# A change to a kernel

A Trainium2 kernel in raw Bass. Each change is traced through the code before it is run; then its result is given, and at the end why.

## The inputs

From the reference program:

~~~python
D_MODEL = 1024
BATCH = 1
SEQ = 256
DEPTH = 1
HEAD_DIM = 64
MOBA_HEADS = 8
NSA_HEADS = 8
NSA_GROUPS = 2
NSA_HPG = NSA_HEADS // NSA_GROUPS
N_HEADS_TOTAL = MOBA_HEADS + NSA_HEADS
MOBA_WIDTH = MOBA_HEADS * HEAD_DIM
NSA_WIDTH = NSA_HEADS * HEAD_DIM
NSA_KV_WIDTH = NSA_GROUPS * HEAD_DIM
MOBA_BLOCK = 256
MOBA_TOPK = 3
CMP_LEN = 32
CMP_STRIDE = 16
CMP_HIDDEN = 256
SEL_BLOCK = 64
SEL_TOPN = 16
WINDOW = 512
NUM_BUCKETS = 32
MAX_DISTANCE = 1024
Q_CHUNK = 64
EPS = 1e-6
NEG = -1e30
BIG = 1e30
SPLIT_SIZES = (MOBA_WIDTH, MOBA_WIDTH, MOBA_WIDTH, MOBA_WIDTH, NSA_WIDTH, NSA_KV_WIDTH, NSA_KV_WIDTH, NSA_KV_WIDTH, NSA_KV_WIDTH, NSA_KV_WIDTH, NSA_KV_WIDTH, 3 * NSA_HEADS, NSA_WIDTH, 2 * D_MODEL)
IN_WIDTH = sum(SPLIT_SIZES)
DEPTH_2 = 2
GRID_W = 64
CTX_LEN = 256
N_Q_HEADS = 8
N_KV_HEADS = 2
ATTN_WIDTH = N_Q_HEADS * HEAD_DIM
KV_WIDTH = 2 * N_KV_HEADS * HEAD_DIM
CONV_CH = D_MODEL - ATTN_WIDTH
CONF_K = 31
ROPE_AXIS_DIM = HEAD_DIM // 2
Q_BLOCK = 128
def setup_inputs(seed=0):
    out = dict(first_inputs(seed))
    for name, value in second_inputs(seed + 1).items():
        if name != "x":
            out[name + "_2"] = value
    for name, value in third_inputs(seed + 2).items():
        if name != "x":
            out[name + "_3"] = value
    return out
def setup_inputs(seed=0):
    import zlib
    import numpy as np
    out = dict(_drawn_inputs(seed))
    spreads = {}
    factors = {'q_norm_a': 2.928,
     'k_norm_a': 3.3,
     'q_norm_b': 4.051,
     'k_norm_cmp': 5.12,
     'k_norm_sel': 4.935,
     'k_norm_win': 4.574,
     'cmp_pos_k': 5.923,
     'cmp_pos_v': 2.68,
     'ev_q_g_2': 8.0,
     'ev_k_g_2': 8.0,
     'ev_ln_b_2': 4.265,
     'mem_norm_3': 8.0,
     'gla_gate_b_3': 3.329,
     'gla_out_norm_3': 13.427,
     'mem_qk_norm_3': 8.0,
     'conv_b_3': 2.91}
    for name, (base, spread) in spreads.items():
        noise = np.random.default_rng([zlib.crc32(name.encode()), seed]).standard_normal(out[name].shape)
        drawn = base * np.exp(spread * noise) if base else spread * noise
        out[name] = jnp.asarray(drawn.astype(out[name].dtype))
    for name, factor in factors.items():
        out[name] = (out[name] * factor).astype(out[name].dtype)
    return out
~~~

## The kernel

This version passes the check below. Parts that the changes do not touch are left out, as marked.

~~~python
from contextlib import ExitStack
import itertools
import math
import numpy as np
import concourse.bass as bass
from concourse import mybir
F32 = mybir.dt.float32
ALU = mybir.AluOpType
ACT = mybir.ActivationFunctionType
AX = mybir.AxisListType
D = 1024
S = 256
P = 128
HD = 64
# ... lines 15 to 19 left out
CAPACITY = 32
FF3 = 2816
FF_TILES = FF3 // P
# ... lines 23 to 35 left out
def constants():
    parts = {}
# ... lines 38 to 52 left out
    row, col = (t // 64).astype(np.float32), (t % 64).astype(np.float32)
# ... lines 54 to 57 left out
    parts["iota"] = np.tile(1 + np.arange(CAPACITY)[None], (P, 1))
    at, where = 0, {}
# ... lines 60 to 89 left out
    at, out = 0, {}
# ... lines 91 to 94 left out
COL_AT, N_COLS = offsets(COLS)
# ... lines 96 to 105 left out
ROW_AT = [offsets(t) for t in ROWS]
# ... lines 107 to 122 left out
class Steps:
    def __init__(self, sem, planned):
        self.sem, self.planned, self.n, self.at = sem, planned, 0, {}
    def signals(self, *names):
        self.n += 1
        for name in names:
            assert name not in self.at, name
            self.at[name] = self.n
        return self.sem, 1
    def after(self, name):
        return self.sem, self.planned[name] if self.planned is not None else 1
    def latest(self):
        return self.sem, self.n
# ... lines 136 to 143 left out
def weight_chunks(A):
    chunks = {}
    def chunk(name, kt, n, *pieces):
# ... lines 147 to 152 left out
        for _ in range(n):
# ... lines 154 to 209 left out
def program(nc, A, out, planned):
# ... lines 211 to 216 left out
        n, _, _, pieces = chunks[name]
# ... lines 218 to 220 left out
    with ctx:
        def sb(name, shape, dt=F32):
# ... lines 223 to 227 left out
        xn = sb("xn", [P, 2, D])
        hT = sb("hT", [P, 8, S])
# ... lines 230 to 244 left out
        bank = [ctx.enter_context(nc.psum_tensor(f"bank{b}", [P, 512], F32)) for b in range(8)]
# ... lines 246 to 257 left out
        def col(name, i=0, n=None):
            at, width = COL_AT[name]
            return cols[:, at + i:at + i + (n or 1)]
        def row(block, name, i=0, n=None, p=P):
            at, width = ROW_AT[block][0][name]
            return rows[0:p, at + i:at + i + (n or width)]
# ... lines 264 to 267 left out
        pe_s, act_s, dve_s, pool_s, sp_s = (Steps(sem(f"{e}_steps"), planned.get(e)) for e in ("pe", "act", "dve", "pool", "sp"))
# ... lines 269 to 275 left out
        def slot(name):
            n, kt, width, _ = chunks[name]
            return ring[:, n % RING, 0:kt * width].rearrange("p (k n) -> p k n", n=width)
        def await_chunk(eng, name):
            eng.wait_ge(landed[chunks[name][0] % RING], landed_at[name])
# ... lines 281 to 288 left out
        def lend(b, *marks):
            freed[b] = marks
# ... lines 291 to 294 left out
        def norm_act(tag, ready):
            a = nc.scalar
            waits(a, *ready)
            a.activation(xn[:, 0, :], x[:, 0, :], ACT.Square, accum_out=stats[:, 0:1]).then_inc(*act_s.signals(f"{tag}.ss0"))
            a.wait_ge(*pool_s.after(f"{tag}.rstd0"))
            a.activation(xn[:, 0, :], x[:, 0, :], ACT.Copy, scale=stats[:, 4:5]).then_inc(*act_s.signals(f"{tag}.xn0"))
        def norm_dve(tag):
            v = nc.vector
            v.wait_ge(*dve_s.latest())
            v.tensor_tensor_reduce(out=xn[:, 1, :], in0=x[:, 1, :], in1=x[:, 1, :], scale=1.0, scalar=0.0,
                                   op0=ALU.mult, op1=ALU.add, accum_out=stats[:, 1:2]).then_inc(*dve_s.signals(f"{tag}.ss"))
            v.wait_ge(*pool_s.after(f"{tag}.rstd"))
            v.tensor_scalar(xn[:, 1, :], x[:, 1, :], stats[:, 5:6], None, ALU.mult).then_inc(*dve_s.signals(f"{tag}.xn1"))
# ... lines 308 to 311 left out
        def squares_dve(tag):
            v = nc.vector
            v.wait_ge(*dve_s.latest())
            v.tensor_tensor_reduce(out=flat_s, in0=x[:, 1, :], in1=x[:, 1, :], scale=1.0, scalar=0.0, op0=ALU.mult, op1=ALU.add,
                                   accum_out=stats[:, 1:2]).then_inc(*dve_s.signals(f"{tag}.ss"))
# ... lines 317 to 339 left out
        def norm_in_place_dve(tag, buf):
            v = nc.vector
            for t in range(2):
                v.wait_ge(*dve_s.latest())
                v.tensor_tensor_reduce(out=s_buf[:, :, :].rearrange("p a b -> p (a b)"), in0=buf[:, t, :], in1=buf[:, t, :], scale=1.0,
                                       scalar=0.0, op0=ALU.mult, op1=ALU.add, accum_out=stats[:, 112 + t:113 + t])\
                    .then_inc(*dve_s.signals(*([f"{tag}.ss"] if t else [])))
            v.wait_ge(*pool_s.after(f"{tag}.rstd"))
            for t in range(2):
                v.tensor_scalar(buf[:, t, :], buf[:, t, :], stats[:, 116 + t:117 + t], None, ALU.mult)\
                    .then_inc(*dve_s.signals(f"{tag}.xn{t}"))
# ... lines 351 to 353 left out
        def head_norm_parts(tag, buf, n_heads, gain, width=HD, scale=None, before=(), scratch_to=None, p=P, tiles=2):
            v = nc.vector
            waits(v, *before)
            sq = (scratch_to if scratch_to is not None else xn)
            n = n_heads * width
            sq = sq[0:p, 0:tiles, 0:n].rearrange("p t (h d) -> p t h d", d=width)
            q = buf.rearrange("p t (h d) -> p t h d", d=width)
            ss = [stats[0:p, 16 + 24 * i:16 + 24 * i + tiles * n_heads].rearrange("p (t h) -> p t h", h=n_heads) for i in range(3)]
            v.tensor_tensor(sq, q, q, ALU.mult).then_inc(*dve_s.signals())
            yield
            v.wait_ge(*dve_s.latest())
            v.tensor_reduce(ss[0], sq, AX.X, ALU.add).then_inc(*dve_s.signals(f"{tag}.ss"))
            yield
            v.wait_ge(*pool_s.after(f"{tag}.rstd"))
            v.tensor_tensor(q, q, ss[2].unsqueeze(3).to_broadcast([p, tiles, n_heads, width]), ALU.mult)\
                .then_inc(*dve_s.signals())
            for t in range(tiles):
                yield
                v.wait_ge(*dve_s.latest())
                g = gain.unsqueeze(1).to_broadcast([p, n_heads, width])
                if scale is None:
                    v.tensor_tensor(q[:, t], q[:, t], g, ALU.mult).then_inc(*dve_s.signals(*([tag] if t == tiles - 1 else [])))
                else:
                    v.scalar_tensor_tensor(out=q[:, t], in0=q[:, t], scalar=scale, in1=g, op0=ALU.mult, op1=ALU.mult)\
                        .then_inc(*dve_s.signals(*([tag] if t == tiles - 1 else [])))
        def rstd_pool(tag, a, b, c, width, by=dve_s, tile=""):
            g = nc.gpsimd
            g.wait_ge(*by.after(f"{tag}.ss{tile}"))
            g.tensor_scalar(b, a, 1.0 / width, EPS, ALU.mult, ALU.add).then_inc(*pool_s.signals())
            g.wait_ge(*pool_s.latest())
            half = constant("minus_half", b.shape[0]).to_broadcast(list(b.shape))
            g.tensor_tensor(c, b, half, ALU.pow).then_inc(*pool_s.signals(f"{tag}.rstd{tile}"))
# ... lines 386 to 390 left out
        def head_norm_pool(tag, n_heads, width=HD, p=P, tiles=2):
            rstd_pool(tag, *[stats[0:p, 16 + 24 * i:16 + 24 * i + tiles * n_heads] for i in range(3)], width)
        def turn_normed_pe(tag, items, norm):
            for t in range(2):
                waits(nc.tensor, normed(norm)[t])
                for i, (src, _, _, _) in enumerate(items):
                    p, b = i // 2, turn_bank(tag, i // 2)
                    if t == 0 and i % 2 == 0:
                        claim(b)
                    at = 256 * (i % 2) + P * t
                    ins = nc.tensor.transpose(bank[b][:, at:at + P], src(t), ident)
# ... lines 402 to 408 stand in the diff
            waits(nc.tensor, *before)
            for i, (src, dst, _, _) in enumerate(items):
                p, b = i // 2, turn_bank(tag, i // 2)
                if i % 2 == 0:
                    claim(b)
                for t in range(tiles):
                    n = dst.shape[0]
                    at = 256 * (i % 2) + P * t
                    ins = nc.tensor.transpose(bank[b][0:n, at:at + tokens], src(t), constant("ident", tokens)[:, 0:tokens])
                if i % 2 or i == len(items) - 1:
                    ins.then_inc(*pe_s.signals(f"{tag}.T{p}"))
                    lend(b, ((act_s, dve_s)[p % 2], f"{tag}.e{p}"))
        def turn_evac(tag, items, parity, before=(), tokens=P, tiles=2):
            eng, steps = ((nc.scalar, act_s), (nc.vector, dve_s))[parity]
            waits(eng, *before)
            for i, (_, dst, scale, shift) in enumerate(items):
                p, b = i // 2, turn_bank(tag, i // 2)
                if p % 2 != parity:
                    continue
                if i % 2 == 0:
                    eng.wait_ge(*pe_s.after(f"{tag}.T{p}"))
                at, n = 256 * (i % 2), dst.shape[0]
                src = bank[b][0:n, at:at + P * (tiles - 1) + tokens]
                if parity == 0:
                    if scale is None:
                        ins = nc.scalar.activation(dst, src, ACT.Copy)
                    elif shift is None:
                        ins = nc.scalar.activation(dst, src, ACT.Copy, scale=scale)
                    else:
                        ins = nc.scalar.activation(dst, src, ACT.Identity, bias=shift, scale=scale)
                elif scale is None:
                    ins = nc.vector.tensor_copy(dst, src)
                elif shift is None:
                    ins = nc.vector.tensor_scalar(dst, src, scale, None, ALU.mult)
                else:
                    ins = nc.vector.tensor_scalar(dst, src, scale, shift, ALU.mult, ALU.add)
                last = i % 2 or i == len(items) - 1
                ins.then_inc(*steps.signals(*([f"{tag}.e{p}"] if last else [])))
        def turned(tag, items):
            n = (len(items) + 1) // 2
            return [((act_s, dve_s)[p % 2], f"{tag}.e{p}") for p in range(max(0, n - 2), n)]
        def feature_items(src, dst, n, scale=None, shift=None):
            return [(lambda t, k=k: src[:, t, P * k:P * k + P], dst[:, k, :], scale(k) if scale else None,
                     shift(k) if shift else None) for k in range(n)]
        def pair_items(src, dst, n, scale=None):
            return feature_items(src, dst, n, (lambda k: scale) if scale is not None else None)
        def twice_dve(tag, src, dst, heads, before=()):
            waits(nc.vector, *before)
            for t in range(src.shape[1]):
                n = src.shape[0]
                for r in range(2):
                    nc.vector.tensor_copy(dst[:, t, 0:heads * P].rearrange("p (h r d) -> p h r d", r=2, d=HD)[:, :, r],
                                          src[:, t].rearrange("p (h d) -> p h d", d=HD))\
# ... lines 462 to 468 stand in the diff
            waits(t_, *before)
            w = slot(chunk)
            n = n or w.shape[2]
            kt = w.shape[1]
# ... lines 473 to 484 stand in the diff
            t_ = nc.tensor
            await_chunk(t_, name)
            waits(t_, *before)
            w = slot(name)
            for t in range(2):
                b = acc_banks(name) + t
# ... lines 491 to 495 left out
                ins.then_inc(*pe_s.signals(f"{name}.acc{t}", *([f"used {name}"] if t else [])))
                lend(b, (by[t], f"{name}.free{t}"))
        def copy_acc(name, dst, tiles, before=(), scale=None):
            for t in tiles:
                eng, steps = ((nc.scalar, act_s), (nc.vector, dve_s))[t]
# ... lines 501 to 507 stand in the diff
                    ins = nc.scalar.activation(d, src, ACT.Copy) if t == 0 else nc.vector.tensor_copy(d, src)
                ins.then_inc(*steps.signals(f"{name}.free{t}"))
        FOUR, THREE, TWO = (4, 5, 2, 3), (4, 5, 2), (4, 2)
        def score_bank(i, scores):
            return bank[scores[i % len(scores)]]
# ... lines 513 to 518 left out
        def attention_pe(tag, units, before=(), also=None, scores=THREE):
# ... lines 520 to 568 left out
        def attention_act(tag, units, before=(), also=None, scores=THREE):
            a = nc.scalar
            waits(a, *before)
            for i in range(len(units) + 3):
                if 2 <= i < len(units) + 2:
                    j, u = i - 2, units[i - 2]
                    a.wait_ge(*pe_s.after(f"{tag}.T{j}"))
                    if j >= 2:
                        a.wait_ge(*pe_s.after(f"{tag}.pv{j - 2}"))
                    kt = -(-u["keys"] // P)
                    n = min(P, u["keys"])
                    a.activation(pT_buf[0:n, j % 2, 0:kt * P], bank[6 + j % 2][0:n, 0:kt * P], ACT.Copy)\
                        .then_inc(*act_s.signals(f"{tag}.pt{j}"))
                if i < len(units):
                    u = units[i]
                    n = u["keys"]
                    a.wait_ge(*dve_s.after(f"{tag}.s{i}"))
                    if i >= 3:
                        a.wait_ge(*pe_s.after(f"{tag}.T{i - 3}"))
                    src = biased(i, n) if u["bias"] is not None else score_bank(i, scores)[:, 0:n]
                    a.activation(exponentials(i, n), src, ACT.Exp, bias=row_min[:, i:i + 1], scale=-1.0,
                                 accum_out=row_sum[:, i:i + 1]).then_inc(*act_s.signals(f"{tag}.p{i}"))
                if also:
                    also(i)
        def attention_dve(tag, units, before=(), also=None, scores=THREE):
# ... lines 594 to 597 left out
            for i in range(len(units) + 3):
# ... lines 599 to 623 left out
                if i >= 3:
                    j, u = i - 3, units[i - 3]
                    f = one_over(j) if u["factor"] is None else weight(j)
                    v.wait_ge(*dve_s.after(f"{tag}.r{j}" if u["factor"] is None else f"{tag}.f{j}"))
                    if u["add"]:
                        v.wait_ge(*dve_s.after(f"{tag}.o{j - 1}" if tag == "diff" else f"{tag}.o{j - 2}"))
# ... lines 630 to 643 left out
        def residual_dve(name, half, gate=None, after=None):
            v = nc.vector
            for t in range(2):
                v.wait_ge(*pe_s.after(f"{name}.acc{t}"))
                src = bank[acc_banks(name) + t][:, 0:512]
                dst = x[:, t, 512 * half:512 * half + 512]
                if gate is not None:
                    tmp = s_buf[:, t, :]
                    v.tensor_tensor(tmp, src, gate[:, 512 * half:512 * half + 512], ALU.mult).then_inc(*dve_s.signals(f"{name}.free{t}"))
                    v.wait_ge(*dve_s.latest())
                    v.tensor_tensor(dst, dst, tmp, ALU.add).then_inc(*dve_s.signals(f"{name}.x{t}"))
                else:
                    v.tensor_tensor(dst, dst, src, ALU.add).then_inc(*dve_s.signals(f"{name}.free{t}", f"{name}.x{t}"))
# ... lines 657 to 719 left out
        def ada_rows_pe(c):
# ... lines 721 to 723 left out
            await_chunk(t_, name)
# ... lines 725 to 732 left out
            ins.then_inc(*pe_s.signals(f"used {name}", *([f"ada.r{l}"] if i == 11 else [])))
# ... lines 734 to 764 left out
        def gm_pe(c, t, k):
            t_ = nc.tensor
            name = f"gm{c}"
            if (t, k) == (0, 0):
                await_chunk(t_, name)
# ... lines 770 to 772 left out
            if k == 7:
                ins.then_inc(*pe_s.signals(f"{name}.acc{t}", *([f"used {name}"] if t else [])))
# ... lines 775 to 867 left out
        def block1_dve():
# ... lines 869 to 875 left out
            def head_norm(name, c0, heads, piece):
                v.wait_ge(*dve_s.latest())
                v.wait_ge(*act_s.after(f"in{piece}.free0"))
                head_norm_dve(name, p1[:, :, c0:c0 + HD * heads], heads, row(0, name), scratch_to=s_buf)
# ... lines 880 to 969 left out
        def block1_pe():
# ... lines 971 to 973 left out
            def project(i, before=()):
                dense_pe(f"in{i}", lambda k: hT[:, k, :], before=before)
# ... lines 976 to 1019 left out
            for dst, at, i in ((bank[7][0:64, 0:64], (0, 64), 0), (bank[7][0:15, 64:128], (0, 15), 1), (bank[7][0:15, 128:192], (32, 47), 1)):
                for j in range(2):
                    c0 = 64 * (2 * i + j)
# ... lines 1023 to 1035 left out
            attention_pe("b1", units1, before=turned("qa", qa_items) + turned("qb", qb_items) + [(dve_s, "cmp.kTc")],
                         also=beside_pe, scores=TWO)
# ... lines 1038 to 1115 left out
        def even_pe():
# ... lines 1117 to 1160 left out
            for i in range(2):
                dense_pe(f"ev_out{i}", lambda k: catT[:, k, :], by=(dve_s, dve_s), before=turned("o2", o_items), late=[(act_s, "ln silu")], late_k=4,
                         beside=beside_out(0) if i else None)
# ... lines 1164 to 1232 left out
        def rope_norm_dve():
# ... lines 1234 to 1238 left out
            ss, rstd = (stats[:, at:at + 16].rearrange("p (t h) -> p t h", h=8) for at in (16, 64))
# ... lines 1240 to 1385 left out
        def beside_out(l):
            tag = f"moe{l}"
            def beside(t, k):
                t_ = nc.tensor
                if t == 0:
                    return
                if k == 0:
                    claim(logits_bank(l), logits_bank(l) + 1, 4, 5)
                    t_.wait_ge(*pool_s.after(f"{tag}.w_r"))
                    for f in range(8):
                        ins = t_.matmul(bank[logits_bank(l) + 1][:, 0:N_EXPERTS], mod[:, l, 3, f, 0:1].to_broadcast([P, P]), w_r[:, f, :],
                                        start=(f == 0), stop=(f == 7))
                    ins.then_inc(*pe_s.signals(f"{tag}.level"))
                    lend(logits_bank(l) + 1, (dve_s, f"{tag}.level"))
                    waits(t_, (dve_s, f"{OUT[l][0]}.x1"))
                    for p in range(2):
                        for i in range(4):
                            ins = t_.transpose(bank[4 + p][:, P * i:P * i + P], expert_tile(i % 2, 2 * p + i // 2), ident)
                        ins.then_inc(*pe_s.signals(f"{tag}.T{p}"))
                        lend(4 + p, (act_s, f"{tag}.e{p}"))
                elif k == 4:
                    claim(6)
                    waits(t_, (dve_s, f"{OUT[l][1]}.x0"))
                    for i in range(4):
                        ins = t_.transpose(bank[6][:, P * i:P * i + P], expert_tile(0, 4 + i), ident)
                    ins.then_inc(*pe_s.signals(f"{tag}.T2"))
                    lend(6, (act_s, f"{tag}.e2"))
                    waits(t_, (act_s, f"{tag}.e1"))
                    for t in range(2):
                        router_pe(l, t, range(4))
# ... lines 1416 to 1436 left out
        def moe_dve(l):
# ... lines 1438 to 1479 left out
            def place_onehot(e0, e1, name):
                shape = [P, e1 - e0, CAPACITY]
# ... lines 1482 to 1484 left out
            def weigh_onehot(e0, e1):
                shape = [P, e1 - e0, CAPACITY]
# ... lines 1487 to 1535 left out
        def moe_act(l):
# ... lines 1537 to 1563 left out
            def serve(i, b):
                done = 2 * i + (N_EXPERTS * l + b)
                used = 12 * i + (96 * l + 6 * b)
                a.wait_ge(moe_used, used + 4)
# ... lines 1568 to 1579 left out
        def mem_kv_act(l, t):
            a = nc.scalar
            waits(a, (pool_s, "nmem.rstd"), (pe_s, f"memkv{l}.acc{t}"))
            a.activation(mkv[l][:, t, :], bank[2 - logits_bank(l) + t][:, :], ACT.Copy, scale=mem_root[:, t:t + 1]).then_inc(*act_s.signals(f"memkv{l}.free{t}"))
# ... lines 1584 to 1590 left out
        def moe_pe(l):
# ... lines 1592 to 1595 left out
            def mem_kv(n):
                name, b = f"memkv{l}", 2 - logits_bank(l)
                for t, i in itertools.islice(mem_steps, n):
                    if i == 0:
                        claim(b + t)
                    if (t, i) == (0, 0):
                        await_chunk(t_, name)
                        waits(t_, *turned(f"hm{l}", hm_items[l]))
                    k = mem_order[t][i]
                    ins = t_.matmul(bank[b + t][:, :], hmT[l][:, k, P * t:P * t + P], slot(name)[:, k, :], start=(i == 0), stop=(i == 7))
                    if i == 7:
                        ins.then_inc(*pe_s.signals(f"{name}.acc{t}", *([f"used {name}"] if t else [])))
# ... lines 1608 to 1642 left out
            for t in range(2):
                waits(t_, (dve_s, f"{tag}.onehot{t}"), (act_s, f"{tag}.xn{t}"))
# ... lines 1645 to 1655 left out
            def serve(i, b):
                done = 2 * i + (N_EXPERTS * l + b)
                opens = isinstance(i, int) and (i, b) == (0, 0)
                def await_part(c):
# ... lines 1660 to 1663 left out
                    if opens:
                        name = f"{tag}_0{PARTS[c]}"
                        await_chunk(t_, name)
# ... lines 1667 to 1730 left out
        def short_pe():
# ... lines 1732 to 1739 left out
            for i in range(2):
                dense_pe(f"sc_out{i}", lambda k: scT[:, k, :], by=(dve_s, dve_s), before=[(dve_s, "sc6.free0")], late=[(dve_s, "sc7.free0")],
                         beside=beside_out(1) if i else None)
        def short_act():
# ... lines 1744 to 1746 left out
            for i in range(8):
# ... lines 1748 to 1752 left out
                nc.scalar.activation(sc_c[i % 2], bank[acc_banks(f"sc{i}")][:, 256:512], ACT.Copy).then_inc(*act_s.signals(f"sc{i}.c"))
        def short_dve():
# ... lines 1755 to 1759 left out
            for i in range(8):
# ... lines 1761 to 1775 left out
                v.tensor_tensor(scT[:, i, :], y, bank[b][:, 0:S], ALU.mult).then_inc(*dve_s.signals(f"sc{i}.free0"))
# ... lines 1777 to 1779 left out
        def final_dve():
            v = nc.vector
            g = row(1, "final_g_2")
            for t in range(2):
                v.wait_ge(*dve_s.latest())
                v.tensor_tensor(xn[:, t, :], x[:, t, :], g, ALU.mult).then_inc(*dve_s.signals())
# ... lines 1786 to 1788 left out
        def final_rows_dve():
            v = nc.vector
            g = row(1, "final_g_2")
            v.wait_ge(*pool_s.after("final.rstd"))
            v.wait_ge(*pe_s.after("ha0.T3"))
# ... lines 1794 to 1796 left out
        def final_act():
# ... lines 1798 to 1801 left out
            for t in range(2):
                a.wait_ge(*act_s.latest())
                a.activation(flat_p, x[:, t, :], ACT.Square, accum_out=stats[:, t:t + 1]).then_inc(*act_s.signals(*(["final.ss"] if t else [])))
        def final_pool():
            g = nc.gpsimd
            half = constant("minus_half").to_broadcast([P, 2])
            g.wait_ge(*act_s.after("final.ss"))
            g.tensor_scalar(stats[:, 8:10], stats[:, 0:2], 1.0 / D, EPS, ALU.mult, ALU.add).then_inc(*pool_s.signals())
            g.wait_ge(*pool_s.latest())
            g.tensor_tensor(stats[:, 6:8], stats[:, 8:10], half, ALU.pow).then_inc(*pool_s.signals("final.rstd"))
# ... lines 1812 to 1817 left out
            g.tensor_tensor(stats[:, 4:6], stats[:, 12:14], half, ALU.pow).then_inc(*pool_s.signals("na0.rstd0", "na0.rstd"))
        MQ = (2304, 2304)
        p3 = [view(0, 2, 2560)] * 2
        mqT = [view(10496, 2, S), view(11808, 2, S)]
        mkT = [view(11008, 2, S), view(12320, 2, S)]
        table3 = view(5120, 6, 384)
        dqT, dkT = view(7424, 6, S), view(8960, 6, S)
# ... lines 1825 to 1831 stand in the diff
                keys = P * (t + 1)
                for m in range(2):
                    diff_units.append(unit(pair(dqT, 2 * h + m, t), pair(dkT, 2 * h + m)[:, 0:keys],
                                           [p3[0][:, k, 1536 + P * h:1536 + P * h + P] for k in range(t + 1)], keys,
                                           p3[0][:, t, P * h:P * h + P], bias=reversed_bias(table3, h, t, keys),
                                           factor=minus_lam if m else None, add=bool(m)))
        mem_units = [[unit(pair(mqT[l], h, t), pair(mkT[l], h), [mkv[l][:, k, 256 + HD * h:256 + HD * h + HD] for k in range(2)], S,
                           p3[l][:, t, MQ[l] + HD * h:MQ[l] + HD * h + HD]) for h0 in (0, 2) for t in range(2) for h in (h0, h0 + 1)] for l in range(2)]
# ... lines 1840 to 1891 left out
        def gla_states_pe():
            t_ = nc.tensor
            waits(t_, (dve_s, "kdec"), (dve_s, "gla2.free1"), (act_s, "gla2.free0"))
# ... lines 1895 to 1903 left out
        def gate_r_pe(steps):
            t_ = nc.tensor
            w = slot("gla3")
            for t, k in steps:
# ... lines 1908 to 1910 left out
                if k == 7:
                    ins.then_inc(*pe_s.signals(f"gla3.acc{t}", *(["used gla3"] if t else [])))
                    lend(6 + t, (act_s, f"silu r{t}"))
        def gla_pe():
            t_ = nc.tensor
            r_steps = list(itertools.product(range(2), range(8)))
            await_chunk(t_, "gla3")
            gate_r_pe(r_steps[0:4])
            claim(0, 1, 2, 3, 4, 5)
            waits(t_, *turned("past", past_items), *turned("future", future_items))
# ... lines 1921 to 1965 left out
        def gla_r4_act():
# ... lines 1967 to 1969 left out
            a.activation(p3[1][:, 0, 2304:2560], src[:, 256:512], ACT.Copy, scale=stats[:, 4:5]).then_inc(*act_s.signals())
            a.activation(p3[1][:, 0, 2048:2304], src[:, 0:256], ACT.Silu, scale=stats[:, 4:5]).then_inc(*act_s.signals("gla4.free0"))
        def gla_r_act():
            a = nc.scalar
            a.wait_ge(*dve_s.after("gla4.free1"))
            a.activation(p3[1][:, 1, 2048:2304], p3[1][:, 1, 2048:2304], ACT.Silu).then_inc(*act_s.signals("silu r4"))
            for t in range(2):
                a.wait_ge(*pe_s.after(f"gla3.acc{t}"))
                a.activation(p3[1][:, t, 1536:2048], bank[6 + t][:, :], ACT.Silu, scale=stats[:, 4 + t:5 + t]).then_inc(*act_s.signals(f"silu r{t}"))
# ... lines 1979 to 1987 left out
        def gla_decay_dve():
# ... lines 1989 to 1994 left out
            waits(v, (act_s, "gla1.free0"))
# ... lines 1996 to 2017 left out
        def gla_dve():
# ... lines 2019 to 2023 left out
            for i in range(2 * NH3 + 1):
# ... lines 2025 to 2036 left out
                if i >= 1:
# ... lines 2038 to 2043 left out
                    v.tensor_tensor_reduce(out=s_buf[:, j % 2, 256:256 + DV], in0=o, in1=o, scale=1.0, scalar=0.0,
                                           op0=ALU.mult, op1=ALU.add, accum_out=gla_ss[0][:, j:j + 1])\
                        .then_inc(*dve_s.signals(*([f"gla norm.ss{t}"] if h == NH3 - 1 else [])))
                next(memory_norm, None)
        def gla_out_parts():
            v = nc.vector
            p = p3[1]
            for j in range(2 * NH3):
                t, h = j // NH3, j % NH3
                o, g = (p[:, t, c + DV * h:c + DV * h + DV] for c in (0, 1536))
                if h == 0:
                    waits(v, (pool_s, f"gla norm.rstd{t}"), (pool_s, f"gains r{t}"))
# ... lines 2056 to 2070 left out
        def down_bank(l, half, t):
            last = acc_banks(f"up{l}_{FF_TILES // 2 - 1}")
# ... lines 2073 to 2075 left out
        def first_up_pe(l):
# ... lines 2077 to 2079 left out
            await_chunk(t_, name)
            w = slot(name)
            claim(b, b + 1)
            waits(t_, (act_s, f"{tag}.e0"), (act_s, f"{tag}.e1"))
# ... lines 2084 to 2094 left out
            t_.wait_ge(*pool_s.after(f"nf{l}.rstd"))
            for t in range(2):
                ins = t_.matmul(bank[4][:, P * t:P * t + P], stats[:, 4 + t:5 + t].to_broadcast([P, P]), ident, start=True, stop=True, skip_group_check=True)
            ins.then_inc(*pe_s.signals(f"{tag}.rstd"))
            lend(4, (dve_s, f"{tag}.rstd"))
            waits(t_, (dve_s, f"{tag}.e2"), (dve_s, f"{tag}.e3"))
            for j in range(4):
                ins = part(j, range(4, 8))
                if j % 2:
                    ins.then_inc(*pe_s.signals(f"{name}.acc{j // 2}", *([f"used {name}"] if j == 3 else [])))
            for t in range(2):
                lend(b + t, (dve_s, f"{name}.free{t}"))
        def ffn_pe(l):
# ... lines 2108 to 2113 left out
            for c in range(6):
                name = f"down{l}_{c}"
                await_chunk(t_, name)
# ... lines 2117 to 2147 left out
        def ffn_dve(l):
# ... lines 2149 to 2154 left out
            v.wait_ge(*pe_s.after(f"hf{l}.rstd"))
            v.tensor_copy(rstd_row, bank[4][:, 0:S]).then_inc(*dve_s.signals(f"hf{l}.rstd"))
            by_token = rstd_row.unsqueeze(1).to_broadcast([P, 2, S])
            for i in range(n + 1):
                if i < n:
                    name = f"up{l}_{i}"
                    for t in range(2):
                        v.wait_ge(*pe_s.after(f"{name}.acc{t}"))
                        v.wait_ge(*dve_s.latest())
                        v.tensor_tensor(up_buf[i % 2][:, 2 * t:2 * t + 2, 2:2 + S], bank[acc_banks(name) + t][:, :].rearrange("p (k s) -> p k s", s=S),
                                        by_token, ALU.mult).then_inc(*dve_s.signals(f"{name}.free{t}"))
# ... lines 2166 to 2184 left out
            for half, t in HALVES:
# ... lines 2186 to 2188 left out
                if (l, half, t) == (0, 0, 1):
                    raw_four_dve("ha1", 1, 5, 0, 4, hT, col("attn_norm_3", 8, 8))
        name3 = (("diff", 5), ("gla", 6))
        diff_ss = [stats[:, at:at + 12] for at in (16, 40, 64)]
        diff_gain = small[:, 384:512]
        def diff_out_pool():
            g = nc.gpsimd
# ... lines 2196 to 2219 stand in the diff
            final_pool()
            g.wait_ge(*dve_s.after("final.x1"))
            g.dma_start(rows[:, 0:ROW_AT[2][1]], A["rows2"].partition_broadcast(P)).then_inc(s_side2["rows2"], 16)
            g.dma_start(table3, bass.AP(scratch.tensor, 16 * 512, [[1, P], [512, 6], [1, 384]])).then_inc(s_side2["bias3"], 16)
            g.dma_start(gate_w, A["gla_gate_w_3"][0]).then_inc(s_side2["gate_w"], 16)
            head_norm_pool("mem q0", 4)
            head_norm_pool("mem k0", 4)
# ... lines 2227 to 2233 stand in the diff
            norm_pool("na1")
            head_norm_pool("mem q1", 4)
            gla_out_pool()
            norm_pool("nf1")
        def piece3(l, i, tile):
            copy_acc(f"{name3[l][0]}{i}", lambda t: p3[l][:, t, 512 * i:512 * i + 512], [tile],
                     before=[(pool_s, f"na{l}.rstd0" if tile == 0 else f"na{l}.rstd")], scale=lambda t: stats[:, 4 + t:5 + t])
        def third_act():
            a = nc.scalar
            final_act()
            piece3(0, 4, 0)
            piece3(0, 0, 0)
# ... lines 2246 to 2258 stand in the diff
            raw_four_act("ha1", 2, 6, 1, 0, hT, col("attn_norm_3", 8, 8))
            piece3(1, 0, 0)
            a.wait_ge(*pe_s.after("gate low"))
            a.activation(glT, bank[4][0:16, 0:S], ACT.Copy).then_inc(*act_s.signals("gate low"))
            piece3(1, 1, 0)
            gla_gate_act()
            piece3(1, 2, 0)
            gla_decay_act()
            gla_r4_act()
            turn_evac("past", past_items, 0)
# ... lines 2269 to 2277 left out
        def third_dve():
# ... lines 2279 to 2283 left out
            def head_norm(tag, buf, heads, gain, *before, **how):
                v.wait_ge(*dve_s.latest())
                head_norm_dve(tag, buf, heads, gain, before=[(act_s, b) for b in before], **how)
            head_norm("mem q0", p3[0][:, :, MQ[0]:MQ[0] + 256], 4, row(2, "mem_qk_norm_3", 0, 64), "diff4.free0")
            piece3(0, 0, 1)
            head_norm("mem k0", mkv[0][:, :, 0:256], 4, row(2, "mem_qk_norm_3", 64, 64), "memkv0.free1")
            piece3(0, 1, 1)
            head_norm("diff q", p3[0][:, :, 0:768], 12, row(2, "diff_qk_norm_3", 0, 64), "diff1.free0")
            for i in range(2):
                lv = [row(2, "diff_lambda_3", 64 * (2 * i + j), 64) for j in range(2)]
# ... lines 2294 to 2301 stand in the diff
            piece3(0, 3, 1)
            v.wait_ge(*act_s.after("lam exps"))
            v.scalar_tensor_tensor(out=minus_lam, in0=stats[:, 123:124], scalar=-0.2, in1=stats[:, 122:123], op0=ALU.add, op1=ALU.subtract)\
                .then_inc(*dve_s.signals())
# ... lines 2306 to 2319 stand in the diff
            raw_four_dve("ha1", 3, 7, 1, 4, hT, col("attn_norm_3", 8, 8))
            piece3(1, 0, 1)
            piece3(1, 1, 1)
            gla_gate_dve()
            piece3(1, 2, 1)
            gla_decay_dve()
            piece3(1, 4, 1)
            turn_evac("past", past_items, 1)
            turn_evac("future", future_items, 1)
# ... lines 2329 to 2339 left out
        def third_pe():
            def project(l, i, before=()):
                dense_pe(f"{name3[l][0]}{i}", lambda k: hT[:, k, :], before=before)
            def out3(l):
                def beside(t, k):
                    tag = f"hf{l}"
                    if (t, k) == (1, 0):
                        for p in range(2):
# ... lines 2348 to 2355 stand in the diff
                def part(t, js):
                    if t or js[0] == SUMS[0]:
                        claim(b + t)
                    for j in js:
                        waits(t_, (act_s, f"ha0.e{SUMS.index(j)}"))
                        for k in (2 * j, 2 * j + 1):
                            ins = t_.matmul(bank[b + t][:, :], hT[:, k, P * t:P * t + P], w[:, k, :], start=(k == 2 * SUMS[0]), stop=(k == 2 * SUMS[3] + 1))
                    return ins
                for n, j in enumerate(SUMS):
                    raw_turn_pe("ha0", n, 4 + j, [(i % 2, 2 * j + i // 2) for i in range(4)], [(dve_s, f"moe1.x{j}")], act_s)
                    if n == 1:
                        await_chunk(t_, name)
# ... lines 2368 to 2370 left out
                part(1, SUMS).then_inc(*pe_s.signals(f"{name}.acc1", f"used {name}"))
                for t in range(2):
                    lend(b + t, ((act_s, dve_s)[t], f"{name}.free{t}"))
            t_ = nc.tensor
            first_third_pe()
            project(0, 0)
# ... lines 2377 to 2387 stand in the diff
                if (t, k) == (0, 4):
                    for i in range(2):
                        raw_turn_pe("ha1", 2 + i, 6 + i, [(1, 4 * i + n) for n in range(4)], [(dve_s, "down0.x11")], (act_s, dve_s)[i])
                elif (t, k) == (1, 0):
                    waits(t_, (act_s, "ha1.e2"), (dve_s, "ha1.e3"))
            dense_pe("gla0", lambda k: hT[:, k, :], before=[(act_s, "ha1.e0"), (dve_s, "ha1.e1")], beside=last_rows)
            gla_low_pe()
            project(1, 1)
# ... lines 2396 to 2408 left out
        def load_plain(sp, name):
            n, kt, width, pieces = chunks[name]
            for c0, src in pieces:
                sp.dma_start(slot(name)[:, :, c0:c0 + src.shape[2]], src).then_inc(landed[n % RING], 16)
# ... lines 2413 to 2430 left out
        def load_moe(sp, l):
            parts = moe_parts(l)
            first = chunks[parts[0]][0]
            for c in range(RING):
# ... lines 2435 to 2441 left out
                sp.wait_ge(*pe_s.after(f"used {names[first + c - RING]}"))
                _, _, _, ((_, src),) = chunks[parts[c]]
                s = (first + c) % RING
                sp.dma_start(expert_slot(ring[:, s, :], parts[c][-2]), src).then_inc(landed[s], 16)
# ... lines 2446 to 2467 left out
        def _(sp):
# ... lines 2469 to 2472 left out
            for name in names:
# ... lines 2474 to 2478 left out
                if n >= RING:
# ... lines 2480 to 2482 left out
                    else:
                        sp.wait_ge(*pe_s.after(f"used {before}"))
# ... lines 2485 to 2539 left out
    _, planned = written(None)
    nc, _ = written(planned)
    r = run_bass_kernel_spmd(nc, [{f"in_{n}": a for n, a in arrays.items()}], core_ids=[0])
    return r.results[0]["out"]
~~~

## The check

Each version is built for the chip and then run in the instruction-level simulator with its race detector on. The run must end, and the outputs must be finite and agree with the reference within bounds. A version can fail by a data race, a semaphore race, a deadlock, NaN or inf, wrong values, a read of memory that it has not written, or a refusal by the build. The simulator fills memory that was never written with NaN and refuses most reads of bytes that still belong to an earlier tile.

## Change 1, to the kernel above

~~~diff
--- before.py
+++ after.py
@@ -402,7 +402,7 @@
                     if t and i % 2:
                         ins.then_inc(*pe_s.signals(f"{tag}.T{p}"))
                         lend(b, ((act_s, dve_s)[p % 2], f"{tag}.e{p}"))
-        IN_FOUR_BANKS = ("h1", "hmoe0", "hmoe1", "ha0", "ha1", "hf0", "hf1", "hctx", "hm0", "hm1", "y", "m", "mix0", "mix1", "dq", "past", "future")
+        IN_FOUR_BANKS = ("h1", "hmoe0", "hmoe1", "ha0", "ha1", "hf0", "hf1", "hctx", "hm0", "hm1", "y", "m", "mix0", "mix0b", "mix1", "dq", "past", "future")
         def turn_bank(tag, pair_no):
             return 4 + pair_no % 4 if tag in IN_FOUR_BANKS else 6 + pair_no % 2
         def turn_pe(tag, items, before=(), tokens=P, tiles=2):
@@ -462,7 +462,9 @@
                         .then_inc(*dve_s.signals(*([tag] if r and t == src.shape[1] - 1 else [])))
         def acc_banks(name):
             return 2 * (acc_order.index(name) % 2)
-        def dense_pe(name, lhsT, chunk=None, by=(act_s, dve_s), before=(), c0=0, n=None, last=True, late=(), late_k=None, beside=None):
+        def acc_bank(name, t):
+            return (3, 5)[t] if name == "diff3" else acc_banks(name) + t
+        def dense_pe(name, lhsT, chunk=None, by=(act_s, dve_s), before=(), c0=0, n=None, last=True, late=(), late_k=None, beside=None, order=None):
             t_ = nc.tensor
             chunk = chunk or name
             await_chunk(t_, chunk)
@@ -473,12 +475,12 @@
             for t in range(2):
                 b = acc_banks(name) + t
                 claim(b)
-                for k in range(kt):
-                    if k == (kt - 1 if late_k is None else late_k):
+                for i, k in enumerate(order or range(kt)):
+                    if i == (kt - 1 if late_k is None else late_k):
                         waits(t_, *late)
                     if beside:
-                        beside(t, k)
-                    ins = t_.matmul(bank[b][:, 0:n], lhsT(k)[:, P * t:P * t + P], w[:, k, c0:c0 + n], start=(k == 0), stop=(k == kt - 1))
+                        beside(t, i)
+                    ins = t_.matmul(bank[b][:, 0:n], lhsT(k)[:, P * t:P * t + P], w[:, k, c0:c0 + n], start=(i == 0), stop=(i == kt - 1))
                 ins.then_inc(*pe_s.signals(f"{name}.acc{t}", *([f"used {chunk}"] if t and last else [])))
                 lend(b, (by[t], f"{name}.free{t}"))
         def dense_T_pe(name, rhs, blocks, by=(dve_s, dve_s), before=()):
@@ -501,7 +503,7 @@
                 waits(eng, *before)
                 eng.wait_ge(*pe_s.after(f"{name}.acc{t}"))
                 d = dst(t)
-                src = bank[acc_banks(name) + t][:, 0:d.shape[-1]]
+                src = bank[acc_bank(name, t)][:, 0:d.shape[-1]]
                 if scale is not None:
                     ins = nc.scalar.activation(d, src, ACT.Copy, scale=scale(t)) if t == 0 else nc.vector.tensor_scalar(d, src, scale(t), None, ALU.mult)
                 else:
@@ -1825,7 +1827,10 @@
         minus_lam = stats[:, 124:125]
         mem_items = [pair_items(p3[l][:, :, MQ[l]:MQ[l] + 256], mqT[l], 2, -ATT_SCALE) + pair_items(mkv[l][:, :, 0:256], mkT[l], 2) for l in range(2)]
         diff_items = pair_items(p3[0][:, :, 0:768], dqT, 6, -ATT_SCALE) + pair_items(p3[0][:, :, 768:1536], dkT, 6)
-        mix_items = [feature_items(p3[l][:, :, 0:768], hT, 6) + feature_items(p3[l][:, :, MQ[l]:MQ[l] + 256], hT[:, 6:8], 2) for l in range(2)]
+        mix_items = [feature_items(p3[0][:, :, MQ[0]:MQ[0] + 256], hT[:, 6:8], 2) + feature_items(p3[0][:, :, 0:512], hT, 4),
+                     feature_items(p3[1][:, :, 0:768], hT, 6) + feature_items(p3[1][:, :, MQ[1]:MQ[1] + 256], hT[:, 6:8], 2)]
+        mix_last = feature_items(p3[0][:, :, 512:768], hT[:, 4:6], 2)
+        DIFF3 = list(itertools.product(range(2), range(8)))
         diff_units = []
         for h in range(6):
             for t in range(2):
@@ -2196,24 +2201,33 @@
             for n, (h, t) in enumerate(itertools.product(range(6), range(2))):
                 g.wait_ge(*dve_s.after(f"diff.o{2 * n + 1}"))
                 o = p3[0][:, t, P * h:P * h + P]
-                g.tensor_tensor(xn[:, t, P * h:P * h + P], o, o, ALU.mult).then_inc(*pool_s.signals(*([f"diff sq{t}"] if h == 5 else [])))
-            for t in range(2):
-                rstd_pool("diff norm", *[b[:, 6 * t:6 * t + 6] for b in diff_ss], P, tile=t)
-        def diff_out_parts():
+                g.tensor_tensor(xn[:, t, P * h:P * h + P], o, o, ALU.mult).then_inc(*pool_s.signals(*([f"diff sq{h}"] if h in (3, 5) and t else [])))
+                if (h, t) in ((3, 1), (5, 1)):
+                    i = h // 4
+                    at, width = (0, 8, 12)[i], (8, 4)[i]
+                    rstd_pool("diff norm", *[b[:, at:at + width] for b in diff_ss], P, tile=i)
+        def diff_sums(i):
             v = nc.vector
-            for t in range(2):
-                v.wait_ge(*pool_s.after(f"diff sq{t}"))
-                v.tensor_reduce(diff_ss[0][:, 6 * t:6 * t + 6], xn[:, t, 0:768].rearrange("p (h d) -> p h d", d=P), AX.X, ALU.add)\
-                    .then_inc(*dve_s.signals(f"diff norm.ss{t}"))
-                yield
-            for j, (t, h) in enumerate(itertools.product(range(2), range(6))):
-                if h == 0:
-                    v.wait_ge(*pool_s.after(f"diff norm.rstd{t}"))
-                o = p3[0][:, t, P * h:P * h + P]
-                v.scalar_tensor_tensor(out=o, in0=o, scalar=diff_ss[2][:, j:j + 1], in1=diff_gain, op0=ALU.mult, op1=ALU.mult)\
-                    .then_inc(*dve_s.signals(*(["diff norm"] if j == 11 else [])))
-                if j % 2:
-                    yield
+            h0, heads, at = ((0, 4, 0), (4, 2, 8))[i]
+            v.wait_ge(*pool_s.after(f"diff sq{(3, 5)[i]}"))
+            for t in range(2):
+                v.tensor_reduce(diff_ss[0][:, at + heads * t:at + heads * t + heads],
+                                xn[:, t, P * h0:P * (h0 + heads)].rearrange("p (h d) -> p h d", d=P), AX.X, ALU.add)\
+                    .then_inc(*dve_s.signals(*([f"diff norm.ss{i}"] if t else [])))
+        def diff_norm(i, parts):
+            v = nc.vector
+            h0, heads, at = ((0, 4, 0), (4, 2, 8))[i]
+            v.wait_ge(*pool_s.after(f"diff norm.rstd{i}"))
+            for n in parts:
+                t, h = n // heads, n % heads
+                o = p3[0][:, t, P * (h0 + h):P * (h0 + h) + P]
+                v.scalar_tensor_tensor(out=o, in0=o, scalar=diff_ss[2][:, at + n:at + n + 1], in1=diff_gain, op0=ALU.mult, op1=ALU.mult)\
+                    .then_inc(*dve_s.signals(*([f"diff norm{i}"] if n == 2 * heads - 1 else [])))
+        def diff_beside_dve(step):
+            if step == 20:
+                diff_sums(0)
+            elif step in (24, 25):
+                diff_norm(0, range(4 * (step - 24), 4 * (step - 24) + 4))
         def third_pool():
             g = nc.gpsimd
             g.wait_ge(*dve_s.after("moe1.x1"))
@@ -2227,7 +2241,7 @@
             head_norm_pool("diff q", 12)
             head_norm_pool("diff k", 12)
             diff_out_pool()
-            g.wait_ge(*dve_s.after("diff norm"))
+            g.wait_ge(*dve_s.after("diff norm1"))
             g.dma_start(w_low, A["w_in_gla_3"][0, :, 2304:2320].rearrange("(k p) n -> p k n", p=P)).then_inc(s_side2["w_low"], 16)
             norm_pool("nf0")
             head_norm_pool("mem k1", 4)
@@ -2246,13 +2260,13 @@
             piece3(0, 1, 0)
             piece3(0, 2, 0)
             turn_evac("mq0", mem_items[0], 0)
-            piece3(0, 3, 0)
+            attention_act("mem0", mem_units[0], scores=TWO, also=lambda step: piece3(0, 3, 0) if step == 6 else None)
             a.wait_ge(*dve_s.after("lam sums"))
             a.activation(stats[:, 122:124], stats[:, 120:122], ACT.Exp).then_inc(*act_s.signals("lam exps"))
             turn_evac("dq", diff_items, 0)
             attention_act("diff", diff_units, scores=FOUR)
-            attention_act("mem0", mem_units[0], scores=FOUR)
             turn_evac("mix0", mix_items[0], 0)
+            turn_evac("mix0b", mix_last, 0)
             ffn_act(0)
             raw_four_act("ha1", 0, 4, 0, 0, hT, col("attn_norm_3", 8, 8))
             squares_act("na1", [(dve_s, "down0.x10")])
@@ -2294,8 +2308,15 @@
                 v.tensor_tensor_reduce(out=s_buf[:, i, 0:64], in0=lv[0], in1=lv[1], scale=1.0, scalar=0.0, op0=ALU.mult, op1=ALU.add,
                                        accum_out=stats[:, 120 + i:121 + i]).then_inc(*dve_s.signals(*(["lam sums"] if i else [])))
             piece3(0, 2, 1)
-            head_norm("diff k", p3[0][:, :, 768:1536], 12, row(2, "diff_qk_norm_3", 64, 64), "diff2.free0")
             turn_evac("mq0", mem_items[0], 1)
+            v.wait_ge(*dve_s.latest())
+            keys_norm = head_norm_parts("diff k", p3[0][:, :, 768:1536], 12, row(2, "diff_qk_norm_3", 64, 64), before=[(act_s, "diff2.free0")])
+            def beside_mem0(step):
+                if step in (0, 1, 5, 6, 7):
+                    next(keys_norm, None)
+            attention_dve("mem0", mem_units[0], scores=TWO, also=beside_mem0)
+            for _ in keys_norm:
+                pass
             v.tensor_scalar(diff_gain, row(2, "diff_out_norm_3"), 0.8, None, ALU.mult).then_inc(*dve_s.signals())
             loaded2(v, "bias3")
             v.memset(table3[0:64, :, 128:192], MASKED).then_inc(*dve_s.signals())
@@ -2306,14 +2327,10 @@
             turn_evac("dq", diff_items, 1)
             v.wait_ge(*dve_s.latest())
             v.wait_ge(*act_s.after("diff3.free0"))
-            attention_dve("diff", diff_units, scores=FOUR)
-            v.wait_ge(*dve_s.latest())
-            diff_norm = diff_out_parts()
-            attention_dve("mem0", mem_units[0], scores=FOUR, also=lambda step: next(diff_norm, None))
-            for _ in diff_norm:
-                pass
-            v.wait_ge(*dve_s.latest())
+            attention_dve("diff", diff_units, scores=FOUR, also=diff_beside_dve)
+            diff_sums(1)
             turn_evac("mix0", mix_items[0], 1)
+            diff_norm(1, range(4))
             out3_dve(0)
             ffn_dve(0)
             squares_dve("na1")
@@ -2348,8 +2365,13 @@
                             raw_turn_pe(tag, p, 4 + p, [(i % 2, 2 * p + i // 2) for i in range(4)], [(dve_s, f"out3_{l}_0.x1")], act_s)
                     elif (t, k) == (1, 4):
                         raw_turn_pe(tag, 2, 6, [(0, 4 + i) for i in range(4)], [(dve_s, f"out3_{l}_1.x0")], dve_s)
+                def last_heads(t, i):
+                    if (t, i) == (0, 5):
+                        turn_pe("mix0b", mix_last, before=[(dve_s, "diff norm1")])
                 for i in range(2):
-                    dense_pe(f"out3_{l}_{i}", lambda k: hT[:, k, :], by=(dve_s, dve_s), before=turned(f"mix{l}", mix_items[l]), beside=beside if i else None)
+                    dense_pe(f"out3_{l}_{i}", lambda k: hT[:, k, :], by=(dve_s, dve_s), before=turned(f"mix{l}", mix_items[l]),
+                             beside=beside if i else last_heads if l == 0 else None, order=(6, 7, 0, 1, 2, 3, 4, 5),
+                             late=[(act_s, "mix0b.e0")] if l == 0 else (), late_k=6)
             def first_third_pe():
                 name = "diff4"
                 w, b = slot(name), acc_banks(name)
@@ -2377,11 +2399,18 @@
             project(0, 1)
             project(0, 2)
             turn_pe("mq0", mem_items[0], before=[(dve_s, "mem k0")])
-            project(0, 3)
+            await_chunk(t_, "diff3")
+            def diff3_pe(step):
+                for t, k in DIFF3[2 * step:2 * step + 2]:
+                    b = acc_bank("diff3", t)
+                    ins = t_.matmul(bank[b][:, :], hT[:, k, P * t:P * t + P], slot("diff3")[:, k, :], start=(k == 0), stop=(k == 7))
+                    if k == 7:
+                        ins.then_inc(*pe_s.signals(f"diff3.acc{t}", *(["used diff3"] if t else [])))
+                        lend(b, ((act_s, dve_s)[t], f"diff3.free{t}"))
+            attention_pe("mem0", mem_units[0], scores=TWO, before=turned("mq0", mem_items[0]), also=diff3_pe)
             turn_pe("dq", diff_items, before=[(dve_s, "diff k")])
             attention_pe("diff", diff_units, scores=FOUR, before=turned("dq", diff_items) + [(act_s, "diff3.free0")])
-            attention_pe("mem0", mem_units[0], scores=FOUR, before=turned("mq0", mem_items[0]))
-            turn_pe("mix0", mix_items[0], before=[(dve_s, "diff norm"), (dve_s, "mem0.o7")])
+            turn_pe("mix0", mix_items[0], before=[(dve_s, "diff norm0")])
             out3(0)
             ffn_pe(0)
             def last_rows(t, k):
~~~

### Trace

1. Hunks in order.
 - `IN_FOUR_BANKS` gains `mix0b`, so its only pair lands in bank 4.
 - `acc_bank` puts `diff3` in banks 3 and 5; `dense_pe` gains `order`, and `copy_acc` reads through `acc_bank`.
 - `mix_items[0]` shrinks to six items; `mix_last` holds features 4 and 5; `DIFF3` lists 16 (t, k) pairs.
 - The diff output norm splits into heads 0-3 and 4-5: pool signals `diff sq3`/`diff sq5`, DVE signals `diff norm0`/`diff norm1`, with stats columns 16.., 40.., 64...
 - `third_pool` waits on `diff norm1`.
 - `third_act` and `third_dve` move mem0 before diff, with `piece3(0, 3, 0)` and the diff k norm beside it.
 - `out3` uses the order 6,7,0..5 and transposes the last heads midway; `third_pe` runs diff3 beside mem0.

2. Banks of diff3. `FOUR, THREE, TWO = (4, 5, 2, 3), (4, 5, 2), (4, 2)`, and pT uses `bank[6 + j % 2]`. With `scores=TWO`, 3 and 5 are not score or pT banks. The PV output banks are in left-out lines; all four score banks and 6, 7 being taken in the FOUR form, they cannot be 3 or 5 there.

3. `diff3_pe` has no `claim`. Is an old reader of bank 3 or 5 still running? Bank 5's preceding printed use is ha0, and `first_third_pe` makes PE wait `(act_s, f"ha0.e{SUMS.index(j)}")` for every j. Bank 3's readers are tile-1 pieces on DVE, `piece3(0, 1, 1)` among them, and they all precede `turn_evac("mq0", mem_items[0], 1)`. mq0 has two pairs, so `turned` gives ACT `mq0.e0` and DVE `mq0.e1`, which `attention_pe` receives as `before`. The DVE count reaching `mq0.e1` includes those reads. Both banks are quiet.

4. diff3 trips. Step 0 does (0,0),(0,1); step 3 does (0,6),(0,7) and signals `diff3.acc0`, bank 3; step 4 opens t=1 in bank 5; step 7 does (1,6),(1,7) and signals `diff3.acc1` and `used diff3`. Eight steps suffice, and there are eight mem0 units. `start=(k == 0)` opens a group in its own bank, so no other group's written-bits are cleared. `await_chunk(t_, "diff3")` precedes it.

5. Readers of diff3. ACT at its step 6 waits for `diff3.acc0`, issued at PE step 3, which needs only earlier ACT steps. DVE's `piece3(0, 3, 1)` stands after mem0 and waits for step 7's signal. Later reuse: dq pair 1 claims bank 5, lent to DVE `diff3.free1`, and the piece precedes DVE's dq evacuation; the diff attention waits `(act_s, "diff3.free0")` for bank 3. No cycle forms.

6. hT lifetime. diff3 still reads hT during mem0. The next printed writer is the mix0 evacuation, which waits for `mix0.T...`, later in PE order. PSUM writes from PE land in issue order by the Trainium skill's PSUM page, and the PE count covers the matmuls.

7. diff k norm beside mem0. The generator needs calls: squares; reduce; multiply by rstd; gain t=0; gain t=1. Steps 0, 1, 5, 6, 7 make exactly five, and the fifth signals `diff k`. Each dependent op has `v.wait_ge(*dve_s.latest())` or the pool wait, and a `latest` wait stands just before the generator. This matters: the VectorE page warns that DRAIN does not make a same-engine read-after-write safe. Inputs: `diff2.free0` covers tile 0, and `piece3(0, 2, 1)` covers tile 1. Its scratch is xn; mem0 already ran beside reductions of live xn data in the passing order, so a clash there would have corrupted that. Pool order mem q0, mem k0, diff q, diff k matches DVE order.

8. mem0 before diff: do shared buffers carry a hazard? ACT's mem0 loop waits `mem0.T7` at i=9, so all exponential buffers are read before diff starts writing. diff's `pt0` waits for `diff.T0`, which PE issues after `mem0.pv7`; the in-order count covers pT_buf. Output overwrites p3[0] columns 2304:2560, already transposed into mqT. mqT starts at 10496, where dkT (8960 plus 6*256) ends, so there is no overlap. The mem0 values in mkv[0] come from ACT before `mq0.e0`.

9. Lambda. ACT now waits `lam sums` after mem0; DVE issued those before mem0. DVE's `lam exps` wait comes after `piece3(0, 3, 1)`, and ACT needs nothing later from DVE. Columns 120:124 are outside the norm's 16:88.

10. Heads 0-3. Unit index is 4h+2t+m, and pool waits `diff.o{2n+1}`; h=3, t=1 gives n=7 and o15, emitted at DVE step 18. At step 20 `diff_sums(0)` waits `diff sq3`, signalled before pool enters `rstd_pool(..., tile=0)`. That waits `diff norm.ss0`, signalled at t=1. Steps 24 and 25 then wait `diff norm.rstd0` and do n=0..3, n=4..7. The loop runs to 26, so both happen. Could DVE and pool lock? Pool needs step 20 only, DVE's step 24 needs that pool result only; it closes.

11. Indices. First part: at 0, width 8, column n = 4t+h. Second: at 8, width 4, column 8+n with n = 2t+h. Both sums and norm agree, within the 12-wide ranges. In-place writes to o follow the pool's reads through `rstd0`/`rstd1`, and the pool had waited on each final o, so the DVE read-after-write is covered too.

12. mix0. Pairs: MQ to hT 6,7 (bank 4, ACT); heads 0,1 (bank 5, DVE); heads 2,3 (bank 6, ACT). `diff norm0` follows mem0.o7 on DVE, so dropping `(dve_s, "mem0.o7")` loses nothing. `turned` yields DVE e1 and ACT e2; e0 precedes e2 on ACT.

13. Last heads. After the diff loop DVE does `diff_sums(1)` (waits sq5, n=11, o23), evacuates mix0 pair 1, then `diff_norm(1, range(4))`, signalling `diff norm1` at n=3. Does PE block DVE? mix0 needs only norm0 and old banks, so DVE proceeds. In out3_0_0 at i=5, PE waits `diff norm1`, claims bank 4 (lent to `mix0.e0`) and transposes; at i=6 it waits `mix0b.e0`, and order[6]=4 is the first read of hT[4]. ACT's mix0b evacuation stands right after mix0 and before ffn. The open accumulation sits in banks 0-3, so transposes in bank 4 leave its bits alone.

14. Second out3 and l=1. `beside` now receives position i, still 0 and 4. hf0's use of bank 4 follows the i=6 wait on `mix0b.e0`. For l=1 `late` is empty and every hT piece is in `turned`; start and stop follow i, so only summation order changes.

15. Removed `latest` waits. Before `turn_evac("mix0", ..., 1)` the destination is hT, not recently written by DVE; the out3 residual reads PE banks and x. `out3_dve` itself is in left-out lines.

16. Weighing. No printed line yields a fault. The riskiest access is the write of banks 3 and 5, closed by `before=turned("mq0", mem_items[0])` and the ha0 waits. Among what stays open is the unprinted handling of TWO score banks inside `attention_pe`, which b1 also uses. The forecast is a pass.

Verdict before the run: it passes the check (chance of passing: 83 in 100).

### Result

The version passed the check. It also gave the right result on a Trainium2 chip.

## Why change 1 passed

A near version deadlocked:

~~~text
DeadlockException: Deadlock detected!
simulate(): machine quiescent with 40 timeline(s) still parked — deadlock:
  core 0 I-1954: parked on SemWait { wait: SyncWait { sync_type: semaphore, id: 115, ant_name: Some("pe_steps"), wait_mode: sem_ge_imm, wait_value: Some(570), wait_reg: None }, receive_overhead_ns: 8 }
  core 0 I-430: parked on SemWait { wait: SyncWait { sync_type: semaphore, id: 115, ant_name: Some("pe_steps"), wait_mode: sem_ge_imm, wait_value: Some(572), wait_reg: None }, receive_overhead_ns: 0 }
[cut]
~~~

From that version to this one:

~~~diff
--- before.py
+++ after.py
@@ -2367,5 +2367,5 @@
                         raw_turn_pe(tag, 2, 6, [(0, 4 + i) for i in range(4)], [(dve_s, f"out3_{l}_1.x0")], dve_s)
                 def last_heads(t, i):
-                    if (t, i) == (0, 6):
+                    if (t, i) == (0, 5):
                         turn_pe("mix0b", mix_last, before=[(dve_s, "diff norm1")])
                 for i in range(2):
~~~

The tightest place is the last-heads insertion in `out3`. `dense_pe` does `waits(t_, *late)` before `beside(t, i)` in the same trip. With `late_k=6`, PE waits for `mix0b.e0` at i=6, ahead of whatever `beside` issues there.

ACT signals `mix0b.e0` only after waiting for `mix0b.T0`, which PE signals inside `turn_pe("mix0b", ...)`. The line `if (t, i) == (0, 5):` issues those transposes one trip earlier, so ACT can answer. At i=6 the matmul takes k=4, the first read of what `mix_last` writes, and at t=1 the wait is already met.

The near version had `(0, 6)`: PE would wait for the evacuation of transposes standing behind that wait in its own stream, a cycle on every schedule. The message shows instructions parked on `pe_steps` at 570 and 572. These are likely consumers of PE steps never reached, ACT's evacuation of `mix0b` perhaps among them; the printed part does not name PE's own wait. The rule, that a wait must not precede in one queue the instruction that leads to its signal, comes from the code and the message.

`diff norm1` does not close another cycle: DVE reaches it after `mix0` pair 1, whose transposes need `diff norm0` and freed banks, not `diff norm1`.

The trace in hindsight. The forecast was right. Step 13 decided it: transposes at i=5, wait at i=6, order[6]=4. It did not state that `late` is waited before `beside` within a trip, which is why i=5 is the last workable place. Step 16 named the write of banks 3 and 5 as riskiest; the near run broke at the step 13 lines instead.

Steps 4, 7 and 10 rest on `also` being called each step in left-out lines; step 2 infers the output banks, and step 7's xn argument leans on the earlier order. The simulator pass settles these doubts for the simulator, including TWO score banks in `attention_pe`; the chip run gave the right result.

To carry over. When a hook inside a matmul loop issues transposes whose evacuation the same loop later waits for, check within one trip whether the wait or the hook comes first, and that the hook's trip precedes the wait.
